# A change to a kernel

A Trainium2 kernel in raw Bass. Each change is traced through the code before it is run; then its result is given, and at the end why.

## The inputs

From the reference program:

~~~python
D_MODEL = 1024
BATCH = 1
SEQ = 256
DEPTH = 2
HEAD_DIM = 64
ROT_DIM = HEAD_DIM // 4
ROPE_THETA = 500000.0
EPS = 1e-6
NEG = -1e30
FORCE_SCORE = 1e9
Q_BLOCK = 128
DSA_HEADS = 8
DSA_WIDTH = DSA_HEADS * HEAD_DIM
DSA_KV_RANK = 128
IDX_HEADS = 4
IDX_DIM = 64
DSA_TOPK_MAX = 256
POOL_GROUPS = 4
POOL_WINDOWS = (2, 4, 8, 16)
POOL_WIDTH = 512
POOL_GDIM = POOL_WIDTH // POOL_GROUPS
NSA_HEADS = 8
NSA_KV_HEADS = 2
NSA_REP = NSA_HEADS // NSA_KV_HEADS
NSA_WIDTH = NSA_HEADS * HEAD_DIM
NSA_KV_COLS = 2 * NSA_KV_HEADS * HEAD_DIM
CMP_LEN = 32
CMP_STRIDE = 16
CMP_HIDDEN = 128
SEL_BLOCK = 64
SEL_N = 8
WINDOW = 256
D_FF = 2816
IN_SPLITS = (
    DSA_WIDTH,
    DSA_KV_RANK,
    IDX_HEADS * IDX_DIM,
    IDX_DIM,
    IDX_HEADS,
    POOL_WIDTH,
    NSA_WIDTH,
    NSA_KV_COLS,
    NSA_KV_COLS,
    NSA_KV_COLS,
    NSA_HEADS * 3,
    3 * D_MODEL,
)
N_IN = sum(IN_SPLITS)
kernel_name = "hybrid_dsa_pool_nsa_macaron"
_drawn_inputs = setup_inputs
def setup_inputs(seed: int = 0) -> dict:
    key = jax.random.key(seed)
    ks = jax.random.split(key, 32)
    def nrm(k, shape, scale):
        return jax.random.normal(k, shape, jnp.float32) * scale
    def gain(k, shape):
        return 1.0 + 0.05 * jax.random.normal(k, shape, jnp.float32)
    L, D, F = DEPTH, D_MODEL, D_FF
    start = jax.random.randint(ks[1], (BATCH, 1), 0, 1024)
    positions = (start + jnp.arange(SEQ, dtype=jnp.int32)[None, :]).astype(jnp.int32)
    return {
        "x": nrm(ks[0], (BATCH, SEQ, D), 1.0),
        "positions": positions,
        "ffn1_norm": gain(ks[2], (L, D)),
        "ffn1_gate": nrm(ks[3], (L, D, F), D ** -0.5),
        "ffn1_up": nrm(ks[4], (L, D, F), D ** -0.5),
        "ffn1_down": nrm(ks[5], (L, F, D), F ** -0.5),
        "mix_norm": gain(ks[6], (L, D)),
        "w_in": nrm(ks[7], (L, D, N_IN), D ** -0.5),
        "dsa_kv_norm": gain(ks[8], (L, DSA_KV_RANK)),
        "dsa_w_ukv": nrm(ks[9], (L, DSA_KV_RANK, 2 * HEAD_DIM), DSA_KV_RANK ** -0.5),
        "pool_w": nrm(ks[10], (L, POOL_GROUPS, POOL_GDIM, POOL_GDIM), POOL_GDIM ** -0.5),
        "pool_scale": gain(ks[11], (L, POOL_WIDTH)),
        "nsa_cmp_pos": nrm(ks[12], (L, 2, CMP_LEN, HEAD_DIM), 0.02),
        "nsa_cmp_w1": nrm(ks[13], (L, 2, CMP_LEN * HEAD_DIM, CMP_HIDDEN), (CMP_LEN * HEAD_DIM) ** -0.5),
        "nsa_cmp_w2": nrm(ks[14], (L, 2, CMP_HIDDEN, HEAD_DIM), CMP_HIDDEN ** -0.5),
        "proj_a": nrm(ks[15], (L, DSA_WIDTH, D), DSA_WIDTH ** -0.5),
        "proj_b": nrm(ks[16], (L, POOL_WIDTH, D), POOL_WIDTH ** -0.5),
        "proj_c": nrm(ks[17], (L, NSA_WIDTH, D), NSA_WIDTH ** -0.5),
        "w_out": nrm(ks[18], (L, D, D), D ** -0.5),
        "ffn2_norm": gain(ks[19], (L, D)),
        "ffn2_gate": nrm(ks[20], (L, D, F), D ** -0.5),
        "ffn2_up": nrm(ks[21], (L, D, F), D ** -0.5),
        "ffn2_down": nrm(ks[22], (L, F, D), F ** -0.5),
        "final_norm": gain(ks[23], (D,)),
    }
def setup_inputs(seed=0):
    import zlib
    import numpy as np
    out = dict(_drawn_inputs(seed))
    spreads = {}
    factors = {'dsa_kv_norm': 4.217, 'nsa_cmp_pos': 8.0}
    for name, (base, spread) in spreads.items():
        noise = np.random.default_rng([zlib.crc32(name.encode()), seed]).standard_normal(out[name].shape)
        drawn = base * np.exp(spread * noise) if base else spread * noise
        out[name] = __import__('jax').numpy.asarray(drawn.astype(out[name].dtype))
    for name, factor in factors.items():
        out[name] = (out[name] * factor).astype(out[name].dtype)
    return out
~~~

## The kernel

This version passes the check below. Parts that the changes do not touch are left out, as marked.

~~~python
import math
from contextlib import ExitStack
import numpy as np
import concourse.bass as bass
from concourse import mybir
F32 = mybir.dt.float32
F32R = mybir.dt.float32r
I32 = mybir.dt.int32
ALU = mybir.AluOpType
ACT = mybir.ActivationFunctionType
AX = mybir.AxisListType
P = 128
L, S, D, F = 2, 256, 1024, 2816
TOKS = S // P
KT = D // P
HD, HALF_ROT = 64, 8
EPS = 1e-6
NEG = -1e30
TAKEN = -3e38
THETA = 500000.0
TOPK = min(256, S // 4)
N_CMP = (S - 32) // 16 + 1
WINDOWS = (2, 4, 8, 16)
DMA_SCRATCH = 4096
ALLOCATED = DMA_SCRATCH + 4 * 32
ALIGN = 8192
UNIT = 2048
RING = 3
CREDIT = RING
PARTS = 2
PART = UNIT // PARTS
FCH = 256
FI = F // FCH
FFN_UNITS = 3 * FI
MIX_UNITS = 33
LAYER_UNITS = 2 * FFN_UNITS + MIX_UNITS
assert FFN_UNITS % RING == 0 and MIX_UNITS % RING == 0
PAD_UNITS = RING
C_CKV, C_IK, C_IW, C_GATE = 0, 128, 192, 196
C_S = 220
C_IQ, C_KVC, C_KVS, C_KVW, C_QN, C_QD, C_U = 220, 476, 732, 988, 1244, 1756, 2268
ZC = 2780
Z_CHUNKS = 6
CHUNKS = 12
W_G1, W_GM, W_G2, W_KVG, W_PSC, W_POS = 0, 8, 16, 24, 25, 29
W_UKV, W_POOL, W_W2 = 61, 189, 701
W_SMALL = 829
W1C = 2 * 16 * P
K_ID, K_FREQ = 0, 128
KC_FIRST = K_FREQ + HALF_ROT
K_CB, K_CMPB, K_VALID, K_BAND = (KC_FIRST + o for o in (0, 256, 288, 290))
BAND0 = P + max(WINDOWS)
BANDC = BAND0 + P
KC = K_BAND + len(WINDOWS) * BANDC
def _nsa(qt):
    return [("sel", qt, 0), ("sel", qt, 1), ("win", qt, 0), ("win", qt, 1), ("cmp", qt, 0)]
BATCHES = _nsa(0) + _nsa(1) + [("dsa", qt, g) for qt in range(2) for g in range(2)]
NB = len(BATCHES)
BANK_END = {("nsa", 0): 5, ("nsa", 1): 10, ("dsa", 0): 12, ("dsa", 1): 14}
LEAD = 2
WARM_UP = 16
def keys_of(b):
    kind, qt, _ = BATCHES[b]
    return N_CMP if kind == "cmp" else P * (qt + 1)
def heads_of(b):
    return 8 if BATCHES[b][0] == "cmp" else 4
def turns_of(b):
    kind, qt, _ = BATCHES[b]
    if kind == "cmp":
        return [[(h, 0) for h in range(grp, 8, 2)] for grp in range(2)]
    return [[(h, kb) for h in (0, 2, 1, 3)] for kb in range(qt + 1)]
def turn_names(b):
    return [f"p{b}_{j}" for j in range(len(turns_of(b)))]
def turn_order():
    names = ["ckv", "kv", "ik", "iq", "kd", "kvc", "ksw", "qn0", "qn1", "hid", "qd0", "qd1", "gelt", "cmpo"]
    extra = {0: ["band0"], 1: ["band1"], 2: ["yb0"], 3: ["yb1"]}
    for k in range(12):
        names += turn_names(k) + extra.get(k, [])
    names += turn_names(12) + turn_names(13) + ["mg0", "mg1", "mg2", "mg3"]
    return names
TURNS = turn_order()
TURN_AT = {n: i for i, n in enumerate(TURNS)}
PER_BANK = [len(TURNS[0::2]), len(TURNS[1::2])]
def trunk(nc, x_in, pos_in, stream, small_in, w1_in, const_in, final_in, out):
    ctx = ExitStack()
    with ctx:
        def sb(name, shape, dt=F32):
            return ctx.enter_context(nc.sbuf_tensor(name, shape, dt))
        def sem(name):
            return ctx.enter_context(nc.semaphore(name))
# ... lines 91 to 102 left out
        gates = sb("gates", [P, TOKS, 3 * D])
        gain = z[:, 0, 0:D]
# ... lines 105 to 127 left out
        sm = sb("sm", [P, 1024])
        probs = [sb("probs0", [P, 1024]), sb("probs1", [P, 1024])]
        pT = sb("pT", [P, 8, P])
        work = sb("work", [P, TOKS, S])
        top8 = sb("top8", [P, TOKS, 8])
        trig = sb("trig", [P, 2, TOKS, 16])
        cos16, sin16 = trig[:, 0], trig[:, 1]
        rot = sb("rot", [P, 2, TOKS, 8, 16])
        stat = sb("stat", [P, 64])
        ss, ms, msh, rs, t0, t1, rs_half, rs_sq = (stat[:, 2 * i : 2 * i + 2] for i in range(8))
        sskv, kms, kmsh, rkv, kt0, kt1 = (stat[:, 16 + 2 * i : 18 + 2 * i] for i in range(6))
        unread = stat[:, 28:29]
        posf = stat[:, 30:32]
        negmax = stat[:, 32:40]
        rowmax = stat[:, 40:48]
        sums = [stat[:, 48 + 8 * i : 56 + 8 * i] for i in range(2)]
        sig = sb("sig", [P, TOKS, 24])
        fac = sb("fac", [P, 8])
        windows = sm[:, :].rearrange("p (y k g n) -> p y k g n", y=2, k=16, g=2)
        ROWS = 2 * 16
        hid_v, hid_t, hid_odd = (oacc[0 : 2 * ROWS, P * i : P * (i + 1)] for i in range(3))
        gelT = oacc[:, 0 : 2 * ROWS].rearrange("p (y n) -> p y n", y=2)
        kcT = sb("kcT", [P, 16])
        vc = ikd[:, 0, :, :]
        posi = sb("posi", [P, TOKS], I32)
        ang = rot[:, 0, :, :, :].rearrange("p t h d -> p (t h d)")[:, 0 : 5 * 16].rearrange("p (s t f) -> p s t f", s=5, t=TOKS)
        def bank(name):
            return ctx.enter_context(nc.psum_tensor(name, [P, 512], F32))
        G = [bank("G0"), bank("G1")]
        T = [bank("T0"), bank("T1")]
        SC = [bank("SC0"), bank("SC1")]
        O = [bank("O0"), bank("O1")]
        ACC = [[SC[0], SC[1]], [O[0], O[1]]]
# ... lines 161 to 168 left out
        small_in_sem = sem("small_in_sem")
        w1_in_sem = sem("w1_in_sem")
        final_in_sem = sem("final_in_sem")
        x_up = sem("x_up")
# ... lines 173 to 175 left out
        squares_done = sem("squares_done")
# ... lines 177 to 195 left out
        negmax_done = sem("negmax_done")
        exp_done = sem("exp_done")
        weighed = sem("weighed")
        roped = sem("roped")
        kv_squares = sem("kv_squares")
        gate_tanh = sem("gate_tanh")
        shifted = sem("shifted")
        windows_done = sem("windows_done")
        gelu_inner = sem("gelu_inner")
        gelu_tanh = sem("gelu_tanh")
        gelu_done = sem("gelu_done")
        merged_done = sem("merged_done")
        out_ready = sem("out_ready")
        out_sent = sem("out_sent")
        dve_step = sem("dve_step")
        pool_step = sem("pool_step")
        block = ctx.enter_context(nc.Block())
        class Steps:
            def __init__(self, eng, s):
                self.eng, self.s, self.n = eng, s, 0
            def restart(self):
                self.eng.sem_clear(self.s)
                self.n = 0
            def then(self, ins, between=None):
                ins.then_inc(self.s, 1)
                self.n += 1
                if between:
                    between()
                self.eng.wait_ge(self.s, self.n)
        def filled(l, name):
            return l * len(TURNS) + TURN_AT[name] + 1
        def wait_drained(eng, l, *names, opening=None):
            last = [0, 0]
            for i in map(TURN_AT.get, names):
                last[i % 2] = max(last[i % 2], i // 2 + 1)
            if opening is not None:
                i = TURN_AT[opening]
                last[i % 2] = max(last[i % 2], i // 2)
            for b in range(2):
                if last[b]:
                    eng.wait_ge(t_drained[b], l * PER_BANK[b] + last[b])
        def turn_bank(name):
            return T[TURN_AT[name] % 2]
        def mark_drained(ins, name):
            ins.then_inc(t_drained[TURN_AT[name] % 2], 1)
        def ffn_base(l, occ):
            return l * LAYER_UNITS + occ * (FFN_UNITS + MIX_UNITS)
        def mix_base(l):
            return l * LAYER_UNITS + FFN_UNITS
        def unit_value(l, n):
            return l * LAYER_UNITS + n + 1 + CREDIT
        def part_value(n, part, base=0):
            return base * PARTS + (n * PARTS + part + 1 + CREDIT * PARTS)
        OPENING = [(0, 0), (1, 0), (0, 1), (1, 1)]
        def wait_g(eng, l, f):
            if f == 1 or f % 2 == 0 and f != 2:
                eng.wait_ge(g_filled, l * 20 + (f + 1) // 2 + 1)
            else:
                n = 0 if f == 2 else f - 1 if f < 24 else 23 + (f - 25) // 2 if f < 36 else 30 + (f - 37)
                eng.wait_ge(unit_used, unit_value(l, FFN_UNITS + n))
        BY_HALF = [(0, 0), (1, 0), (0, 1), (1, 1)]
        def lift_of(l, which):
            return l * 3 + which
        def after(l, occ):
            return (l + 1, 0) if occ else (l, 1)
        LIFT_GAIN = [W_G1, W_GM, W_G2]
        LIFT_LEAD = [3, 11, 3]
        LIFT_NEEDS = [[1, 2, 3, 4], [1, 2, 3, 4], [1, 3, 3, 4]]
        MERGED_ORDER = BY_HALF
        @block.sync
        def _(sp):
            def load_unit(j, n):
                sp.dma_start(raw[j][:, :], stream[n, :, :].rearrange("u p n -> p (u n)")).then_inc(raw_in[j], 16)
            x_v = x_in.rearrange("(t p) d -> p t d", p=P)
            sp.dma_start(x[:, 0, :], x_v[:, 0, :]).then_inc(x_in_sem[0], 16)
            sp.dma_start(const[:, 0:KC_FIRST], const_in[:, 0:KC_FIRST]).then_inc(first_const_in_sem, 16)
            load_unit(0, slice(0, 1))
            sp.dma_start(small[:, :], small_in[0, :, :]).then_inc(small_in_sem, 16)
            load_unit(1, slice(1, 2))
            sp.dma_start(x[:, 1, :], x_v[:, 1, :]).then_inc(x_in_sem[1], 16)
            load_unit(2, slice(2, 3))
            sp.dma_start(const[:, KC_FIRST:KC], const_in[:, KC_FIRST:KC]).then_inc(const_in_sem, 16)
            n_units = L * LAYER_UNITS + PAD_UNITS
            with sp.Fori(1, n_units // RING) as r:
                for j in range(RING):
                    sp.wait_ge(hi_done, r * RING * PARTS + (j + 1) * PARTS)
                    sp.wait_ge(lo_done, r * RING * PARTS + (j + 1) * PARTS)
                    load_unit(j, bass.ds(r * RING + j, 1))
            for j in range(1, RING):
                sp.wait_ge(raw_in[j], n_units // RING * 16)
            sp.wait_ge(x_up, 4 * (3 * L))
            sp.dma_start(gain, final_in.partition_broadcast(P)).then_inc(final_in_sem, 16)
            out_v = out.rearrange("(t p) d -> p t d", p=P)
            for tok in range(TOKS):
                for half in range(2):
                    sl = slice(half * 512, half * 512 + 512)
                    sp.wait_ge(out_ready, 2 * tok + half + 1)
                    sp.dma_start(out_v[:, tok, sl], x[:, tok, sl]).then_inc(out_sent, 16)
            sp.wait_ge(out_sent, 16 * 2 * TOKS)
        @block.gpsimd
        def _(pool):
            pool.dma_start(posi[:, :], pos_in).then_inc(pos_in_sem, 16)
            for tok in range(TOKS):
                pool.wait_ge(x_in_sem[tok], 16)
                pool.nop().then_inc(x_up, 2)
            steps = Steps(pool, pool_step)
            def series_term(n):
                return (-1.0) ** (n // 2) / float(math.factorial(n))
            def rope(cols, heads, last):
                v = cols.rearrange("p t (h d) -> p t h d", d=HD)
                c = cos16[:, :, :].unsqueeze(2).to_broadcast([P, TOKS, heads, 16])
                s = sin16[:, :, :].unsqueeze(2).to_broadcast([P, TOKS, heads, 16])
                a, b = rot[:, 0, :, 0:heads, :], rot[:, 1, :, 0:heads, :]
                pool.tensor_tensor(a, v[:, :, :, 0:16], c, ALU.mult)
                pool.tensor_tensor(b[:, :, :, 0:8], v[:, :, :, 8:16], s[:, :, :, 0:8], ALU.mult)
                steps.then(pool.tensor_tensor(b[:, :, :, 8:16], v[:, :, :, 0:8], s[:, :, :, 8:16], ALU.mult))
                o = pool.tensor_tensor(v[:, :, :, 0:16], a, b, ALU.add)
                if last:
                    o.then_inc(roped, 1)
                else:
                    steps.then(o)
# ... lines 317 to 352 left out
            for l in range(L):
# ... lines 354 to 376 left out
                for gg in range(4):
                    y_, g = gg // 2, gg % 2
                    for ko in range(2):
                        k = slice(8 * ko, 8 * ko + 8)
                        tokens = kvcT[:, gg, 16 * ko : 16 * ko + 16 * N_CMP].rearrange(
                            "p (n k two) -> p k n two", k=8, two=2)[:, :, :, 0]
                        posn = small[:, W_POS + 16 * y_ + 8 * ko : W_POS + 16 * y_ + 8 * ko + 8]
                        ins = pool.tensor_tensor(
                            windows[:, y_, k, g, 0:N_CMP], tokens, posn.unsqueeze(2).to_broadcast([P, 8, N_CMP]), ALU.add)
                for y_ in range(2):
                    ins = pool.memset(windows[:, y_, :, :, N_CMP:16], 0.0)
                ins.then_inc(windows_done, 1)
                pool.wait_ge(gz_drained, l * 24 + 10)
                pool.wait_ge(roped, l * 8 + 7)
                rope(z[:, :, C_QD : C_QD + 512], 8, True)
                pool.wait_ge(roped, l * 8 + 8)
        @block.scalar
        def _(act):
            def round_unit(s):
                for c in range(0, UNIT, PART):
                    act.activation(whi[s][:, c : c + PART], raw[s][:, c : c + PART], ACT.Copy).then_inc(hi_done, 1)
            def split(l, at, u):
                n = at + u
                s = n % RING
                act.wait_ge(raw_in[s], (l * (LAYER_UNITS // RING) + n // RING + 1) * 16)
                act.wait_ge(unit_used, l * LAYER_UNITS + (n + 1))
                round_unit(s)
            def split_in_loop(l, i, at, u):
                n = at + u
                s = n % RING
                act.wait_ge(raw_in[s], (l * (LAYER_UNITS // RING) + i + n // RING + 1) * 16)
                act.wait_ge(unit_used, l * LAYER_UNITS + i * RING + (n + 1))
                round_unit(s)
            def lift(l, which, tok):
                v = lift_of(l, which)
                if which == 0 and tok == 0:
                    act.wait_ge(small_in_sem, (l + 1) * 16)
                for half in range(2):
                    act.wait_ge(xt_filled, v * 4 + 2 * tok + half + 1)
                    for k in range(4):
                        g = LIFT_GAIN[which] + half * 4 + k
                        act.activation(
                            xhi[:, half * 4 + k, tok * P : (tok + 1) * P], T[half][:, k * P : (k + 1) * P],
                            ACT.Copy, scale=small[:, g : g + 1],
                        ).then_inc(xhi_done, 1)
            def square(v, tok):
                if tok:
                    act.wait_ge(x_up, (v + 1) * 4)
                    act.wait_ge(squares_done, v * 2 + 1)
                act.activation(
                    probs[0][:, :], x[:, tok, :], ACT.Square, accum_out=ss[:, tok : tok + 1]
                ).then_inc(squares_done, 1)
            def ffn(l, occ):
                o = l * 2 + occ
                at = occ * (FFN_UNITS + MIX_UNITS)
# ... lines 432 to 438 left out
                def swish(g, tok, last_unit):
                    if tok:
                        act.wait_ge(unit_used, last_unit + 1 + CREDIT)
                    else:
                        act.wait_ge(gu_filled, g + 1)
                    act.activation(tg[:, tok, :], G[tok][:, 0:FCH], ACT.Tanh, scale=rs_half[:, tok : tok + 1]).then_inc(
                        tanh_done, 1
                    )
                def round_h(n, j, turned):
                    act.wait_ge(ht_filled, n)
                    act.activation(hThi[j].rearrange("p k t -> p (k t)"), turned, ACT.Copy).then_inc(ht_hi_done, 1)
                by_dve = hT.rearrange("p k t -> p (k t)")
                act.wait_ge(rstd_done, lift_of(l, 2 * occ) + 1)
                if occ == 0:
                    act.wait_ge(merged_done, l * 4 + 1)
# ... lines 454 to 457 left out
                else:
                    act.wait_ge(xlo_done, (lift_of(l, 2) + 1) * 16)
                    act.dma_start(
                        small[:, :], small_in[bass.ds(l + 1, 1), :, :].rearrange("l p n -> p (l n)")
                    ).then_inc(small_in_sem, 16)
                swish(o * FI, 0, None)
                split(l, at, 3)
# ... lines 465 to 489 left out
            def mixer(l):
                at = FFN_UNITS
                act.wait_ge(rstd_done, lift_of(l, 1) + 1)
                def drain_z(f):
                    c, tok = OPENING[f] if f < 4 else (f // 2, f % 2)
                    wait_g(act, l, f)
                    lo, hi = (0, C_S) if c == 0 else (C_S + (c - 1) * 512, C_S + c * 512)
                    act.activation(
                        z[:, tok, lo:hi], G[f % 2][:, 0 : hi - lo], ACT.Copy, scale=rs[:, tok : tok + 1]
                    ).then_inc(gz_drained, 1)
                def drain_gate(c, tok):
                    wait_g(act, l, 2 * c + tok)
                    o = (c - Z_CHUNKS) * 512
                    act.activation(
                        gates[:, tok, o : o + 512], G[tok][:, :], ACT.Tanh, scale=rs_half[:, tok : tok + 1]
                    ).then_inc(gz_drained, 1)
                def drain(name, dst, src, **kw):
                    act.wait_ge(t_filled, filled(l, name))
                    mark_drained(act.activation(dst, src, kw.pop("func", ACT.Copy), **kw), name)
                def relu(qt):
                    n = P * (qt + 1)
                    act.wait_ge(s_filled, l * (NB + 2) + qt + 1)
                    if qt:
                        act.wait_ge(index_summed, l * 2 + 1)
                    rl = sm[:, 0 : 4 * n].rearrange("p (a b n) -> p a b n", a=2, b=2)
                    for half in range(2):
                        ins = act.activation(
                            rl[:, :, half, :], SC[half][:, 0 : 2 * n].rearrange("p (a n) -> p a n", a=2),
                            ACT.Relu, scale=1.0 / 16,
                        )
                    ins.then_inc(s_drained, 1)
                def exps(b):
                    n, nh = keys_of(b), heads_of(b)
                    w = 16 if n == N_CMP else n
                    act.wait_ge(negmax_done, l * NB + b + 1)
                    if b >= 2:
                        act.wait_ge(t_filled, filled(l, turn_names(b - 2)[-1]))
                    for hh in range(nh):
                        ins = act.activation(
                            probs[b % 2][:, hh * w : hh * w + n], sm[:, hh * w : hh * w + n], ACT.Exp,
                            scale=0.125, bias=negmax[:, hh : hh + 1], accum_out=sums[b % 2][:, hh : hh + 1],
                        )
                    ins.then_inc(exp_done, 1)
                def drain_probs(b):
                    if b:
                        act.wait_ge(values_done, l * NB + b)
                    rows = N_CMP if BATCHES[b][0] == "cmp" else P
                    for j, name in enumerate(turn_names(b)):
                        n = len(turns_of(b)[j])
                        drain(
                            name, pT[0:rows, 4 * j : 4 * j + n, :].rearrange("p b q -> p (b q)"),
                            turn_bank(name)[0:rows, 0 : n * P],
                        )
                def split_y(name, dst, ks):
                    tok = MERGED_ORDER[int(name[-1])][0]
                    act.wait_ge(t_filled, filled(l, name))
                    act.activation(
                        dst[:, ks : ks + 4, tok * P : (tok + 1) * P],
                        turn_bank(name)[:, :].rearrange("p (k t) -> p k t", k=4), ACT.Copy,
                    ).then_inc(t_hi_done, 1)
                def split_mg(j):
                    split_y(f"mg{j}", xhi, 4 * MERGED_ORDER[j][1])
                def split_o(branch, tok, dst, ks):
                    act.wait_ge(values_done, l * NB + BANK_END[branch, tok])
                    act.activation(
                        dst[:, ks : ks + 4, tok * P : (tok + 1) * P],
                        O[tok][:, :].rearrange("p (k t) -> p k t", k=4), ACT.Copy,
                    ).then_inc(t_hi_done, 1)
# ... lines 558 to 560 left out
                for tok in range(TOKS):
# ... lines 562 to 565 left out
                    ).then_inc(kv_squares, 1)
                act.activation(sig[:, :, :], z[:, :, C_GATE : C_GATE + 24], ACT.Tanh, scale=0.5).then_inc(gate_tanh, 1)
                split(l, at, 3)
                split(l, at, 4)
# ... lines 570 to 600 left out
                act.wait_ge(gelu_inner, l + 1)
                act.activation(hid_t, hid_t, ACT.Tanh, scale=0.7978845608028654).then_inc(gelu_tanh, 1)
                split(l, at, 11)
                drain_z(10)
# ... lines 605 to 665 left out
                split(l, at, 34)
                square(lift_of(l, 2), 0)
                square(lift_of(l, 2), 1)
                lift(l, 2, 1)
                split(l, at, 35)
            act.nop().then_inc(hi_done, CREDIT * PARTS)
            act.wait_ge(raw_in[0], 16)
            act.wait_ge(unit_used, 1)
            round_unit(0)
            for l in range(L):
                ffn(l, 0)
                mixer(l)
                ffn(l, 1)
            for tok in range(TOKS):
                act.wait_ge(x_up, 12 * L + 2 * tok + 2)
                square(3 * L, tok)
            act.wait_ge(small_in_sem, (L + 1) * 16)
        @block.vector
        def _(dve):
            steps = Steps(dve, dve_step)
            def split(l, at, u):
                n = at + u
                for part in range(PARTS):
                    dve.wait_ge(hi_done, part_value(n, part, l * LAYER_UNITS))
                    subtract_hi(n % RING, part)
            def split_in_loop(l, i, at, u):
                n = at + u
                for part in range(PARTS):
                    dve.wait_ge(hi_done, part_value(n, part, l * LAYER_UNITS + i * RING))
                    subtract_hi(n % RING, part)
            def subtract_hi(s, part):
                c = slice(part * PART, (part + 1) * PART)
                dve.tensor_tensor(
                    wlo[s][:, c], raw[s][:, c], whi[s][:, c].bitcast(F32), ALU.subtract
                ).then_inc(lo_done, 1)
            def rsqrt(sumsq, m, mh, r, a, b, n, between=None):
                def then(ins):
                    steps.then(ins, between)
                then(dve.tensor_scalar(m, sumsq, 1.0 / n, EPS, ALU.mult, ALU.add))
                dve.tensor_scalar(r.bitcast(I32), m.bitcast(I32), -0.5, float(0x5F3759DF), ALU.mult, ALU.add)
                then(dve.tensor_scalar(mh, m, -0.5, None, ALU.mult))
                for _ in range(3):
                    then(dve.tensor_tensor(a, r, r, ALU.mult))
                    then(dve.tensor_tensor(b, a, mh, ALU.mult))
                    then(dve.scalar_tensor_tensor(r, b, 1.5, r, ALU.add, ALU.mult))
            def lift_tile(l, which, tok, kt):
                if kt % 4 == 0:
                    dve.wait_ge(xhi_done, lift_of(l, which) * 16 + tok * 8 + kt + 4)
                sl = slice(tok * P, (tok + 1) * P)
                g = LIFT_GAIN[which] + kt
                dve.scalar_tensor_tensor(
                    xlo[:, kt, sl], T[kt // 4][:, kt % 4 * P : (kt % 4 + 1) * P], small[:, g : g + 1],
                    xhi[:, kt, sl].bitcast(F32), ALU.mult, ALU.subtract,
                ).then_inc(xlo_done, 1)
            def lift_first(l, which):
                if which == 0:
                    dve.wait_ge(small_in_sem, (l + 1) * 16)
                for kt in range(KT):
                    lift_tile(l, which, 0, kt)
            def lift_second(l, which):
                steps.restart()
                dve.wait_ge(squares_done, lift_of(l, which) * 2 + 2)
                order = iter([None] * LIFT_LEAD[which] + list(range(KT)))
                def between():
                    kt = next(order, None)
                    if kt is not None:
                        lift_tile(l, which, 1, kt)
                rsqrt(ss, ms, msh, rs, t0, t1, D, between)
                dve.tensor_scalar(rs_half, rs, 0.5, None, ALU.mult)
                dve.tensor_tensor(rs_sq, rs, rs, ALU.mult).then_inc(rstd_done, 1)
                for kt in order:
                    if kt is not None:
                        lift_tile(l, which, 1, kt)
            def ffn(l, occ):
# ... lines 740 to 746 left out
                def swiglu(g, tok, chain):
                    dve.wait_ge(tanh_done, g * 2 + tok + 1)
                    chain(dve.scalar_tensor_tensor(h[:, tok, :], tg[:, tok, :], 1.0, G[tok][:, 0:FCH], ALU.add, ALU.mult))
                    dve.scalar_tensor_tensor(
                        h[:, tok, :], h[:, tok, :], rs_sq[:, tok : tok + 1], G[tok][:, FCH : 2 * FCH], ALU.mult, ALU.mult
                    ).then_inc(h_done, 1)
                def turn_h(g):
                    dve.wait_ge(h_done, g * 2 + 2)
                    blocks = h.rearrange("p t (k c j) -> p t k c j", k=2, c=4)
                    turned = hT.rearrange("p k (t r i) -> p t k r i", t=TOKS, r=4)
                    for r in range(4):
                        for c in range(4):
                            ins = dve.transpose(
                                turned[32 * c : 32 * c + 32, :, :, r, :], blocks[32 * r : 32 * r + 32, :, :, c, :])
                    ins.then_inc(ht_filled, 1)
                def rest_of_h(n, j, turned):
                    dve.wait_ge(ht_hi_done, n)
                    dve.tensor_tensor(
                        hTlo[j].rearrange("p k t -> p (k t)"), turned,
                        hThi[j].rearrange("p k t -> p (k t)").bitcast(F32), ALU.subtract,
                    ).then_inc(ht_lo_done, 1)
                by_dve = hT.rearrange("p k t -> p (k t)")
                def x_update(tok):
                    if tok:
                        dve.wait_ge(unit_used, unit_value(l, at + FFN_UNITS - 1))
                    else:
                        dve.wait_ge(acc_done, o + 1)
                    for half in range(2):
                        sl = slice(half * 512, half * 512 + 512)
                        dve.scalar_tensor_tensor(
                            x[:, tok, sl], ACC[tok][half][:, :], 0.25, x[:, tok, sl], ALU.mult, ALU.add
                        ).then_inc(x_up, 1)
                steps.restart()
                dve.wait_ge(rstd_done, lift_of(l, 2 * occ) + 1)
                swiglu(o * FI, 0, steps.then)
                split(l, at, 3)
# ... lines 783 to 797 left out
                last = FI - 1
                steps.restart()
                dve.wait_ge(ht_filled, o * FI + last)
                swiglu(o * FI + last, 0, steps.then)
                split(l, at, 3 * last + 2)
                swiglu(o * FI + last, 1, steps.then)
                split(l, at, 3 * last + 3)
                rest_of_h(o * FI + FI, 1, T[0][:, :])
                if (l, occ) != (L - 1, 1):
                    m, which = after(l, occ)
                    split(l, at, FFN_UNITS + 1)
                    x_update(0)
                    lift_first(m, which)
                    x_update(1)
                    split(l, at, FFN_UNITS + 2)
                    lift_second(m, which)
                else:
                    x_update(0)
                    x_update(1)
            def mixer(l):
                at = FFN_UNITS
                then = steps.then
                def index_scores(qt):
                    n = P * (qt + 1)
                    dve.wait_ge(s_drained, l * (NB + 2) + qt + 1)
                    w = work[:, qt, 0:n]
                    for hh in range(4):
                        r = sm[:, hh * n : (hh + 1) * n]
                        iw = z[:, qt, C_IW + hh : C_IW + hh + 1]
                        if hh == 0:
                            then(dve.tensor_scalar(w, r, iw, None, ALU.mult))
                        else:
                            ins = dve.scalar_tensor_tensor(w, r, iw, w, ALU.mult, ALU.add)
                            if hh == 3:
                                ins.then_inc(index_summed, 1)
                                dve.wait_ge(index_summed, l * 2 + qt + 1)
                            else:
                                then(ins)
                    then(dve.tensor_tensor(w, w, const[:, K_CB + S - n : K_CB + S], ALU.add))
                def topk_round():
                    for qt in range(2):
                        ins = dve.max(top8[:, qt, :], work[:, qt, 0 : P * (qt + 1)])
                    then(ins)
                    for qt in range(2):
                        w = work[:, qt, 0 : P * (qt + 1)]
                        ins = dve.match_replace(w, top8[:, qt, :], w, TAKEN)
                    then(ins)
                def selection_bias():
                    for qt in range(2):
                        w = work[:, qt, 0 : P * (qt + 1)]
                        ins = dve.tensor_scalar(w, w, 0.5 * TAKEN, NEG, ALU.is_ge, ALU.mult)
                    then(ins)
                    for qt in range(2):
                        n = P * (qt + 1)
                        w = work[:, qt, 0:n]
                        ins = dve.tensor_tensor(w, w, const[:, K_CB + S - n : K_CB + S], ALU.min)
                    then(ins)
# ... lines 855 to 893 left out
                def split_o(n_hi, tok, dst_hi, dst_lo, ks):
                    dve.wait_ge(t_hi_done, l * 10 + n_hi)
                    sl = slice(tok * P, (tok + 1) * P)
                    dve.tensor_tensor(
                        dst_lo[:, ks : ks + 4, sl], O[tok][:, :].rearrange("p (k t) -> p k t", k=4),
                        dst_hi[:, ks : ks + 4, sl].bitcast(F32), ALU.subtract).then_inc(o_drained, 1)
                def split_y(name, n_hi, dst_hi, dst_lo, ks):
                    tok = MERGED_ORDER[int(name[-1])][0]
                    dve.wait_ge(t_hi_done, l * 10 + n_hi)
                    sl = slice(tok * P, (tok + 1) * P)
                    mark_drained(dve.tensor_tensor(
                        dst_lo[:, ks : ks + 4, sl], turn_bank(name)[:, :].rearrange("p (k t) -> p k t", k=4),
                        dst_hi[:, ks : ks + 4, sl].bitcast(F32), ALU.subtract), name)
                def gated(b_, branch, half, tok):
# ... lines 908 to 912 left out
                    total = gates[:, tok, D + half * 512 : D + half * 512 + 512]
                    dve.scalar_tensor_tensor(own, own, 1.0, G[tok][:, :], ALU.add, ALU.mult).then_inc(gp_drained, 1)
                    dve.wait_ge(gp_drained, l * 12 + f - 24 + 1)
                    if b_:
# ... lines 917 to 950 left out
                dve.wait_ge(gelu_tanh, l + 1)
                dve.scalar_tensor_tensor(hid_t, hid_t, 1.0, hid_v, ALU.add, ALU.mult).then_inc(gelu_done, 1)
                mask_and_max(0)
                split(l, at, 12)
# ... lines 955 to 998 left out
                def split_mg(j):
                    split_y(f"mg{j}", 7 + j, xhi, xlo, 4 * MERGED_ORDER[j][1])
# ... lines 1001 to 1009 left out
                split_mg(3)
                def x_update(half, tok):
                    sl = slice(half * 512, half * 512 + 512)
                    wait_g(dve, l, 36 + 2 * half + tok)
                    dve.scalar_tensor_tensor(
                        x[:, tok, sl], G[tok][:, :], 0.5, x[:, tok, sl], ALU.mult, ALU.add
                    ).then_inc(x_up, 1)
                x_update(0, 0)
                split(l, at, 32)
                x_update(0, 1)
                split(l, at, 33)
                x_update(1, 0)
                lift_first(l, 2)
                split(l, at, 34)
                x_update(1, 1)
                lift_second(l, 2)
                split(l, at, 35)
            dve.nop().then_inc(lo_done, CREDIT * PARTS)
            dve.nop().then_inc(merged_done, 1)
            for part in range(PARTS):
                dve.wait_ge(hi_done, part_value(0, part))
                subtract_hi(0, part)
            for l in range(L):
                steps.restart()
                ffn(l, 0)
                mixer(l)
                ffn(l, 1)
            dve.wait_ge(squares_done, 6 * L + 2)
            rsqrt(ss, ms, msh, rs, t0, t1, D)
            dve.wait_ge(final_in_sem, 16)
            for tok in range(TOKS):
                for half in range(2):
                    sl = slice(half * 512, half * 512 + 512)
                    dve.scalar_tensor_tensor(
                        x[:, tok, sl], x[:, tok, sl], rs[:, tok : tok + 1], gain[:, sl], ALU.mult, ALU.mult
                    ).then_inc(out_ready, 1)
        @block.tensor
        def _(pe):
            def mm3(o, ahi, alo, bhi, blo, first, last):
                pe.matmul(o, ahi, bhi, start=first, stop=False)
                pe.matmul(o, ahi, blo, start=False, stop=False)
                return pe.matmul(o, alo, bhi, start=False, stop=last)
            def wait_part(l, n, part):
                pe.wait_ge(lo_done, part_value(n, part, l * LAYER_UNITS))
            def lift(l, which, tok, half):
                v, j = lift_of(l, which), 2 * tok + half
                pe.wait_ge(x_up, v * 4 + LIFT_NEEDS[which][j])
                if tok:
                    pe.wait_ge(xlo_done, v * 16 + 4 * (j - 1))
                for k in range(4):
                    c = half * 512 + k * P
                    ins = pe.transpose(T[half][:, k * P : (k + 1) * P], x[:, tok, c : c + P], ident)
                ins.then_inc(xt_filled, 1)
            def wait_lifted(l, which, tok, kt):
                pe.wait_ge(xlo_done, lift_of(l, which) * 16 + tok * 8 + kt + 1)
            def gemm_half(o, tok, hi, lo, k0, s, n, first, last, unit=None, before=None):
                for k in range(4):
                    if unit and k % 2 == 0:
                        unit(k // 2)
                    if before:
                        before(k0 + k)
                    sl = slice(tok * P, (tok + 1) * P)
                    ins = mm3(
                        o[:, 0:n], hi[:, k0 + k, sl], lo[:, k0 + k, sl], whi[s][:, k * n : (k + 1) * n],
                        wlo[s][:, k * n : (k + 1) * n], first and k == 0, last and k == 3,
                    )
                return ins
            def ffn(l, occ):
# ... lines 1078 to 1083 left out
                def gate_up(i, tok, peeled=False):
# ... lines 1085 to 1088 left out
                    for a in range(2):
# ... lines 1090 to 1092 left out
                        def unit(part):
                            pe.wait_ge(lo_done, part_value(slot + a, part, base))
                        def lifted(kt):
                            wait_lifted(l, which, tok, kt)
                        ins = gemm_half(
                            G[tok], tok, xhi, xlo, 4 * a, (slot + a) % RING, 512, a == 0, a == 1,
                            unit=None if tok else unit, before=lifted if peeled else None)
                        if tok and a == 0:
                            ins.then_inc(unit_used, 1)
                    ins.then_inc(unit_used if tok else gu_filled, 1)
                def turn_h(n):
                    pe.wait_ge(h_done, n * 2)
                    for k in range(2):
                        for tok in range(TOKS):
                            ins = pe.transpose(
                                T[0][:, k * S + tok * P : k * S + (tok + 1) * P], h[:, tok, k * P : (k + 1) * P], ident)
                    ins.then_inc(ht_filled, 1)
                def down(n, base, u, first=False, between=None, turn=None):
                    s, j = u % RING, 1 if between else 0
                    pe.wait_ge(ht_lo_done, n)
                    for tok in range(TOKS):
                        sl = slice(tok * P, (tok + 1) * P)
                        for half in range(2):
                            if between:
                                between(tok, half)
                            if turn is not None and tok and half == 0:
                                turn_h(turn)
                            for k in range(2):
                                if tok == 0 and half == 0:
                                    pe.wait_ge(lo_done, part_value(u, k, base))
                                c = k * D + half * 512
                                ins = mm3(
                                    ACC[tok][half][:, :], hThi[j][:, k, sl], hTlo[j][:, k, sl], whi[s][:, c : c + 512],
                                    wlo[s][:, c : c + 512], first and k == 0, between is not None and k == 1,
                                )
                        if tok:
                            ins.then_inc(unit_used, 1)
                        elif between:
                            ins.then_inc(acc_done, 1)
                def lift_between(tok, half):
                    if (l, occ) != (L - 1, 1) and tok and half:
                        m, nxt = after(l, occ)
                        lift(m, nxt, 0, 0)
                        lift(m, nxt, 0, 1)
                gate_up(0, 0, peeled=True)
                gate_up(0, 1, peeled=True)
                gate_up(1, 0)
                gate_up(1, 1)
# ... lines 1141 to 1150 left out
            def mixer(l):
# ... lines 1152 to 1174 left out
                def unit_gemm(g, u, hi, lo, k0, tok, first, last):
                    def unit(part):
                        wait_part(l, at + u, part)
                    return gemm_half(
                        G[g], tok, hi, lo, k0, (at + u) % RING, 512, first, last, unit=None if tok else unit)
                def open_turn(name, *needs):
                    wait_drained(pe, l, *needs, opening=name)
                    return turn_bank(name)
                def turn(name, tiles, rows=P):
                    t = open_turn(name)
                    for n, src in enumerate(tiles):
                        ins = pe.transpose(t[0:rows, n * P : (n + 1) * P], src, ident)
                    ins.then_inc(t_filled, 1)
                def scores(si, qT, kT_, pairs, qt, n):
                    if si:
                        pe.wait_ge(s_drained, l * (NB + 2) + si)
                    for j, pr in enumerate(pairs):
                        for half in range(2):
                            rows = slice(half * HD, (half + 1) * HD)
                            ins = pe.matmul(
                                SC[half][:, j * n : (j + 1) * n], qT[rows, pr, qt * P : (qt + 1) * P], kT_[rows, 0:n],
                                start=True, stop=True)
                    ins.then_inc(s_filled, 1)
                def batch_scores(b):
                    kind, qt, g = BATCHES[b]
                    if b == 0:
                        wait_drained(pe, l, "qn0", "qn1", "ksw")
                    if kind == "cmp" and qt == 0:
                        wait_drained(pe, l, "cmpo")
                    if kind == "dsa" and qt == 0 and g == 0:
                        wait_drained(pe, l, "qd0", "qd1", "kd")
                    qT = qdT if kind == "dsa" else qnT
                    keys = {"sel": kswT[:, 0, :], "win": kswT[:, 1, :], "cmp": kcT, "dsa": kdT}[kind]
                    pairs = range(4) if kind == "cmp" else range(2 * g, 2 * g + 2)
                    scores(b + 2, qT, keys, pairs, qt, keys_of(b))
                def batch_turn(b):
                    n = keys_of(b)
                    w = 16 if n == N_CMP else n
                    bw = min(n, P)
                    pe.wait_ge(weighed, l * NB + b + 1)
                    for j, name in enumerate(turn_names(b)):
                        turn(
                            name,
                            [probs[b % 2][:, hh * w + kb * P : hh * w + kb * P + bw] for hh, kb in turns_of(b)[j]],
                            rows=bw)
# ... lines 1220 to 1244 left out
                def wait_roped(n):
                    pe.wait_ge(roped, l * 8 + n)
                def pairs_of(col, n):
                    return [z[:, tok, col + P * pr : col + P * (pr + 1)] for pr in n for tok in range(TOKS)]
# ... lines 1249 to 1343 left out
                def project(b_, half, hi, lo, k0, toks=range(TOKS)):
                    for tok in toks:
                        f = 24 + 4 * b_ + 2 * half + tok
                        if f < 26:
                            pe.wait_ge(gz_drained, l * 24 + f - 1)
                        else:
                            pe.wait_ge(gp_drained, l * 12 + f - 25)
                        ins = unit_gemm(tok, 23 + 2 * b_ + half, hi, lo, k0, tok, True, True)
                        ins.then_inc(unit_used if tok else g_filled, 1)
# ... lines 1353 to 1364 left out
                def turn_mg(j):
                    tok, half = MERGED_ORDER[j]
                    pe.wait_ge(merged_done, l * 4 + j + 2)
                    turn(f"mg{j}", [gates[:, tok, D + half * 512 + k * P : D + half * 512 + (k + 1) * P] for k in range(4)])
# ... lines 1369 to 1373 left out
                for n in range(2):
                    for tok in range(TOKS):
# ... lines 1376 to 1378 left out
                        else:
                            pe.wait_ge(x_up, lift_of(l, 2) * 4 + f - 37)
                        for a in range(2):
                            u = 29 + 2 * n + a
# ... lines 1383 to 1399 left out
IN_SPLITS = (512, 128, 256, 64, 4, 512, 512, 256, 256, 256, 24, 3072)
PAIRED = [0, 4, 1, 5, 2, 6, 3, 7]
def _tiles(w):
    k, n = w.shape
    return w.reshape(k // P, P, n).transpose(1, 0, 2).reshape(P, -1)
def _ffn_units(gate, up, down):
    units = []
    def gu(i):
        c = slice(i * FCH, (i + 1) * FCH)
        w = np.concatenate([gate[:, c], up[:, c]], axis=1)
        units.extend([_tiles(w[:512]), _tiles(w[512:])])
    def dn(i):
        units.append(_tiles(down[i * FCH : (i + 1) * FCH]))
# ... lines 1413 to 1458 left out
def kernel(x, positions, ffn1_norm, ffn1_gate, ffn1_up, ffn1_down, mix_norm, w_in,
# ... lines 1460 to 1495 left out
    for name, v in arrays.items():
        arrays[name] = v = np.ascontiguousarray(v)
        args.append(nc.dram_tensor(name, v.shape, mybir.dt.from_np(v.dtype), kind="ExternalInput").ap())
    args.append(nc.dram_tensor("out", (S, D), F32, kind="ExternalOutput").ap())
# ... lines 1500 to 1503 left out
~~~

## The check

Each version is built for the chip and then run in the instruction-level simulator with its race detector on. The run must end, and the outputs must be finite and agree with the reference within bounds. A version can fail by a data race, a semaphore race, a deadlock, NaN or inf, wrong values, a read of memory that it has not written, or a refusal by the build. The simulator fills memory that was never written with NaN and refuses most reads of bytes that still belong to an earlier tile.

## Change 1, to the kernel above

~~~diff
--- before.py
+++ after.py
@@ -138,6 +138,8 @@
         sskv, kms, kmsh, rkv, kt0, kt1 = (stat[:, 16 + 2 * i : 18 + 2 * i] for i in range(6))
         unread = stat[:, 28:29]
         posf = stat[:, 30:32]
+        ss_rest, ms_part = kt0, kt1
+        scaled = gates[:, :, 0:D]
         negmax = stat[:, 32:40]
         rowmax = stat[:, 40:48]
         sums = [stat[:, 48 + 8 * i : 56 + 8 * i] for i in range(2)]
@@ -205,7 +207,10 @@
         gelu_tanh = sem("gelu_tanh")
         gelu_done = sem("gelu_done")
         merged_done = sem("merged_done")
-        out_ready = sem("out_ready")
+        last_half_done = sem("last_half_done")
+        gained = sem("gained")
+        last_rstd_done = sem("last_rstd_done")
+        out_ready = [sem(f"out_ready{i}") for i in range(TOKS)]
         out_sent = sem("out_sent")
         dve_step = sem("dve_step")
         pool_step = sem("pool_step")
@@ -286,11 +291,10 @@
             sp.wait_ge(x_up, 4 * (3 * L))
             sp.dma_start(gain, final_in.partition_broadcast(P)).then_inc(final_in_sem, 16)
             out_v = out.rearrange("(t p) d -> p t d", p=P)
-            for tok in range(TOKS):
-                for half in range(2):
-                    sl = slice(half * 512, half * 512 + 512)
-                    sp.wait_ge(out_ready, 2 * tok + half + 1)
-                    sp.dma_start(out_v[:, tok, sl], x[:, tok, sl]).then_inc(out_sent, 16)
+            for tok, half in ((1, 0), (0, 0), (1, 1), (0, 1)):
+                sl = slice(half * 512, half * 512 + 512)
+                sp.wait_ge(out_ready[tok], half + 1)
+                sp.dma_start(out_v[:, tok, sl], scaled[:, tok, sl]).then_inc(out_sent, 16)
             sp.wait_ge(out_sent, 16 * 2 * TOKS)
         @block.gpsimd
         def _(pool):
@@ -390,6 +394,11 @@
                 pool.wait_ge(roped, l * 8 + 7)
                 rope(z[:, :, C_QD : C_QD + 512], 8, True)
                 pool.wait_ge(roped, l * 8 + 8)
+            pool.wait_ge(final_in_sem, 16)
+            for half in range(2):
+                sl = slice(half * 512, half * 512 + 512)
+                pool.wait_ge(x_up, 12 * L + half + 1)
+                pool.tensor_tensor(scaled[:, 0, sl], x[:, 0, sl], gain[:, sl], ALU.mult).then_inc(gained, 1)
         @block.scalar
         def _(act):
             def round_unit(s):
@@ -676,10 +685,21 @@
                 ffn(l, 0)
                 mixer(l)
                 ffn(l, 1)
+            act.wait_ge(small_in_sem, (L + 1) * 16)
             for tok in range(TOKS):
-                act.wait_ge(x_up, 12 * L + 2 * tok + 2)
-                square(3 * L, tok)
-            act.wait_ge(small_in_sem, (L + 1) * 16)
+                for half in range(2):
+                    sums_to = (ss, ss_rest)[half][:, tok : tok + 1]
+                    act.wait_ge(x_up, 12 * L + 2 * tok + half + 1)
+                    if tok or half:
+                        act.wait_ge(squares_done, 6 * L + 2 * tok + half)
+                    act.activation(
+                        probs[0][:, 0:512], x[:, tok, half * 512 : half * 512 + 512], ACT.Square, accum_out=sums_to
+                    ).then_inc(squares_done, 1)
+            act.wait_ge(last_rstd_done, 1)
+            for half in range(2):
+                sl = slice(half * 512, half * 512 + 512)
+                act.wait_ge(gained, half + 1)
+                act.activation(scaled[:, 0, sl], scaled[:, 0, sl], ACT.Copy, scale=rs[:, 0:1]).then_inc(out_ready[0], 1)
         @block.vector
         def _(dve):
             steps = Steps(dve, dve_step)
@@ -811,9 +831,6 @@
                     x_update(1)
                     split(l, at, FFN_UNITS + 2)
                     lift_second(m, which)
-                else:
-                    x_update(0)
-                    x_update(1)
             def mixer(l):
                 at = FFN_UNITS
                 then = steps.then
@@ -1034,15 +1051,39 @@
                 ffn(l, 0)
                 mixer(l)
                 ffn(l, 1)
-            dve.wait_ge(squares_done, 6 * L + 2)
-            rsqrt(ss, ms, msh, rs, t0, t1, D)
-            dve.wait_ge(final_in_sem, 16)
+            steps.restart()
             for tok in range(TOKS):
                 for half in range(2):
                     sl = slice(half * 512, half * 512 + 512)
+                    dve.wait_ge(last_half_done, 2 * tok + half + 1)
                     dve.scalar_tensor_tensor(
-                        x[:, tok, sl], x[:, tok, sl], rs[:, tok : tok + 1], gain[:, sl], ALU.mult, ALU.mult
-                    ).then_inc(out_ready, 1)
+                        x[:, tok, sl], ACC[tok][half][:, :], 0.25, x[:, tok, sl], ALU.mult, ALU.add
+                    ).then_inc(x_up, 1)
+                    if tok:
+                        if half == 0:
+                            dve.wait_ge(final_in_sem, 16)
+                        dve.wait_ge(x_up, 12 * L + 2 * tok + half + 1)
+                        dve.tensor_tensor(scaled[:, tok, sl], x[:, tok, sl], gain[:, sl], ALU.mult).then_inc(gained, 1)
+            dve.wait_ge(squares_done, 6 * L + 3)
+            steps.then(dve.tensor_scalar(ms_part, ss, 1.0 / D, EPS, ALU.mult, ALU.add))
+            dve.wait_ge(squares_done, 6 * L + 4)
+            steps.then(dve.scalar_tensor_tensor(ms, ss_rest, 1.0 / D, ms_part, ALU.mult, ALU.add))
+            dve.tensor_scalar(rs.bitcast(I32), ms.bitcast(I32), -0.5, float(0x5F3759DF), ALU.mult, ALU.add)
+            steps.then(dve.tensor_scalar(msh, ms, -0.5, None, ALU.mult))
+            for n in range(3):
+                for tok in range(TOKS):
+                    r, b = rs[:, tok : tok + 1], t1[:, tok : tok + 1]
+                    ins = dve.scalar_tensor_tensor(b, r, msh[:, tok : tok + 1], r, ALU.mult, ALU.mult)
+                steps.then(ins)
+                ins = dve.scalar_tensor_tensor(rs, t1, 1.5, rs, ALU.add, ALU.mult)
+                if n < 2:
+                    steps.then(ins)
+            ins.then_inc(last_rstd_done, 1)
+            dve.wait_ge(last_rstd_done, 1)
+            dve.wait_ge(gained, 4)
+            for half in range(2):
+                sl = slice(half * 512, half * 512 + 512)
+                dve.tensor_scalar(scaled[:, 1, sl], scaled[:, 1, sl], rs[:, 1:2], None, ALU.mult).then_inc(out_ready[1], 1)
         @block.tensor
         def _(pe):
             def mm3(o, ahi, alo, bhi, blo, first, last):
@@ -1109,6 +1150,7 @@
                     ins.then_inc(ht_filled, 1)
                 def down(n, base, u, first=False, between=None, turn=None):
                     s, j = u % RING, 1 if between else 0
+                    very_last = between is not None and (l, occ) == (L - 1, 1)
                     pe.wait_ge(ht_lo_done, n)
                     for tok in range(TOKS):
                         sl = slice(tok * P, (tok + 1) * P)
@@ -1125,6 +1167,10 @@
                                     ACC[tok][half][:, :], hThi[j][:, k, sl], hTlo[j][:, k, sl], whi[s][:, c : c + 512],
                                     wlo[s][:, c : c + 512], first and k == 0, between is not None and k == 1,
                                 )
+                            if very_last:
+                                ins.then_inc(last_half_done, 1)
+                        if very_last:
+                            continue
                         if tok:
                             ins.then_inc(unit_used, 1)
                         elif between:
~~~

### Trace

1. The hunks in order.
 - Names: `ss_rest, ms_part = kt0, kt1` (`stat` columns 24:26 and 26:28) and `scaled = gates[:, :, 0:D]`.
 - Semaphores: `last_half_done`, `gained` and `last_rstd_done` are new; `out_ready` becomes a list of two.
 - Sync: the output DMAs read `scaled`, in the order (1,0), (0,0), (1,1), (0,1).
 - GpSimd: two new multiplies of `x[:, 0]` by `gain` into `scaled[:, 0]`, each incrementing `gained`.
 - ScalarE: the `small_in_sem` wait moves up; four half squares follow; then two scalings of `scaled[:, 0]`.
 - VectorE: the last FFN's `x_update` pair goes; a tail does the update per half, `scaled[:, 1]`, the reciprocal root and the last scaling.
 - TensorE: `very_last` increments `last_half_done` four times and skips `unit_used` and `acc_done`.

2. Do the aliases collide with live bytes? `sskv` starts at column 16, so `kt0` is 24:26 and `kt1` is 26:28, below `unread` at 28. They serve the kv norm inside the mixer. ScalarE's first write of `ss_rest` follows `x_up` 26, raised by VectorE long after its last kv-norm step. `ss` is 0:2, `ms` 2:4, `msh` 4:6, `rs` 6:8 and `t1` 10:12, so nothing in the tail overlaps.
 For `gates[:, :, 0:D]`, the final merged turns read `D + half * 512`, the middle third. The first third is a gate input that VectorE rewrites before the output projection. The body of `gated` is partly left out. The printed `merged_done` wait precedes the turns, whose results feed the matmuls before the mixer's `x_up` increments. Those uses end before 24.

3. TensorE: do the removed increments starve anyone? In `down`, the last call gives (0,0), (0,1), (1,0), (1,1) one increment each, on the third matmul of k = 1. The Trainium skill states that matmuls start and complete in program order, so a value of n covers the first n accumulators.
 `acc_done` was awaited by `x_update(0)`, and the last unit's `unit_used` by `x_update(1)`; both calls are gone for this FFN. Could ScalarE still need that count for a pad unit? The unit at `FFN_UNITS` waits for the unit three before it, 30, not 32. Sync waits by itself for `raw_in[1]` and `raw_in[2]`, which fits pads 1 and 2 being loaded but not consumed. ScalarE's FFN lines are partly left out, so this is not taken further. No printed wait needs either missing increment.
 `ACC[0]` is `SC[0]`, `SC[1]` and `ACC[1]` is `O[0]`, `O[1]`. VectorE therefore reads one bank while TensorE writes another.

4. `x_up` by number, L = 2. GpSimd contributes 4, and five updates of 4 bring it to 24 = 12L. The tail raises 25, 26 (token 0) and 27, 28 (token 1). GpSimd waits for 25 and 26, ScalarE for 25 to 28, and VectorE for its own 27 and 28. `x` is not overwritten afterwards, so these reads are ordered. `gain` is loaded after `x_up` 24, and both multiplying engines wait for `final_in_sem` 16 first.

5. `squares_done`: six lifts of two squares give 12. The half squares give 13 (token 0 half 0), 14, 15 (token 1 half 0) and 16. ScalarE waits for 13, 14 and 15 before each reuse of `probs[0][:, 0:512]`. VectorE waits for 15 before reading `ss`, whose columns are written at 13 and 15, and for 16 before `ss_rest`, written at 14 and 16. The counts match.

6. The root: `ms_part = ss/D + EPS`, then `ms = ss_rest/D + ms_part`. Each round forms `t1 = rs * msh * rs` for tokens 0 and 1, then `rs = (t1 + 1.5) * rs`, with `msh = -0.5 ms`. That is the same Newton step as `rsqrt`, three times. Each dependent step waits through `steps.then`, and the third waits on `last_rstd_done`. `steps.restart()` follows a chain whose waits VectorE has already passed. The values are right if the inputs are.

7. Operands: GpSimd touches only `x`, `gain` and `scaled`, all SBUF. VectorE's update has one PSUM input, `ACC[tok][half]`. ScalarE's `scale=rs[:, 0:1]` is a per-partition pointer. All are legal.

8. `gained` has two producers. GpSimd does `pool.tensor_tensor(scaled[:, 0, sl], ...).then_inc(gained, 1)` twice, and VectorE does `dve.tensor_tensor(scaled[:, tok, sl], ...).then_inc(gained, 1)` twice with tok = 1. Is there an order between them? GpSimd's half 0 needs `x_up` 25 and its half 1 needs 26. VectorE's first needs `last_half_done` 3 and `x_up` 27, its second 28. Nothing makes VectorE wait for GpSimd before `dve.wait_ge(gained, 4)`, which follows all four increments and is safe.

9. Which value does ScalarE wait for? `act.wait_ge(gained, half + 1)`: 1, then 2, meant as GpSimd's first and second halves of token 0. Before that comes `act.wait_ge(last_rstd_done, 1)`. Does it order GpSimd? `last_rstd_done` comes from VectorE's last Newton step, after `squares_done` 16, and ScalarE's squares wait only on `x_up`, `squares_done` and `small_in_sem`. No GpSimd increment lies on that path.
 It does place VectorE's own two `gained` increments earlier in VectorE's stream. When ScalarE reaches the wait, `gained` can already be 2 from `scaled[:, 1]` alone, and both waits, for 1 and for 2, pass with GpSimd's count at zero. Conversely, if GpSimd is early, its increments only raise the same count further. GpSimd's increments are not needed there.

10. Consequence on the data: ScalarE's in-place `act.activation(scaled[:, 0, sl], scaled[:, 0, sl], ...)` is then not ordered after GpSimd's write of those bytes. By likely timing GpSimd, released at 25 and 26, finishes before the Newton chain, so values may come out right. The Trainium skill treats engines as independent processors synchronised only by semaphores, so elapsed time is no order. The wait is reached before the unprotected read.

11. The stores: `out_ready[0]` is raised only by ScalarE and `out_ready[1]` only by VectorE, each 1 then 2 by half. Sync's waits `half + 1` match the half being sent. `out_sent` is awaited only at its full 64.

12. Weighing. The tail's arithmetic, counts and banks hold. The one fault is `gained`, shared by GpSimd and VectorE with no order between them, and waited on by ScalarE at 1 and 2, where VectorE's increments suffice. It holds on every schedule as a missing order. The data race on `scaled[:, 0]` follows from it and comes later. The forecast is a semaphore race at `gained`, with a reported data race as the second possibility.

Verdict before the run: it fails with a semaphore race (chance of passing: 4 in 100).

### Result

The version failed with a data race.

~~~text
RaceCondition: Single-core race (core 0)
READ(gates) without proper synchronization with prior op WRITE(gates) which is Pool instruction #153, but this READ is only synchronized with Pool instructions through #152.
Prior Instruction I-377 :  PL TensorTensor wait:S[x_up]>=25 out=[dt.float32@gates_set:[[6144, 128], [1, 512]]] in=[dt.float32@x_set:[[2048, 128], [1, 512]], dt.float32@z_set:[[5560, 128], [1, 512]]] op=AluOpType.mult  update:S[gained]++1
Current Instruction I-1669 : ACT Activation wait:S[gained]>=1 out=[dt.float32@gates_set:[[6144, 128], [1, 512]]] in=[dt.float32@gates_set:[[6144, 128], [1, 512]], 0, dt.float32@stat_set+6:[[64, 128], [1, 1]], 0] func=ActivationFunctionType.Copy  update:S[out_ready0]++1
~~~

## Trying a fix

Steps 8 to 10 found this fault. Activation I-1669 passes `S[gained]>=1` on VectorE's increments, so its read of `gates` is ordered only through Pool #152, not after Pool #153, I-377. The second half has the same gap. GpSimd's products need their own semaphore.

~~~diff
--- before.py
+++ after.py
@@ -209,5 +209,5 @@
         merged_done = sem("merged_done")
         last_half_done = sem("last_half_done")
-        gained = sem("gained")
+        gained = [sem(f"gained{i}") for i in range(TOKS)]
         last_rstd_done = sem("last_rstd_done")
         out_ready = [sem(f"out_ready{i}") for i in range(TOKS)]
@@ -399,5 +399,5 @@
                 sl = slice(half * 512, half * 512 + 512)
                 pool.wait_ge(x_up, 12 * L + half + 1)
-                pool.tensor_tensor(scaled[:, 0, sl], x[:, 0, sl], gain[:, sl], ALU.mult).then_inc(gained, 1)
+                pool.tensor_tensor(scaled[:, 0, sl], x[:, 0, sl], gain[:, sl], ALU.mult).then_inc(gained[0], 1)
         @block.scalar
         def _(act):
@@ -699,5 +699,5 @@
             for half in range(2):
                 sl = slice(half * 512, half * 512 + 512)
-                act.wait_ge(gained, half + 1)
+                act.wait_ge(gained[0], half + 1)
                 act.activation(scaled[:, 0, sl], scaled[:, 0, sl], ACT.Copy, scale=rs[:, 0:1]).then_inc(out_ready[0], 1)
         @block.vector
@@ -1064,5 +1064,5 @@
                             dve.wait_ge(final_in_sem, 16)
                         dve.wait_ge(x_up, 12 * L + 2 * tok + half + 1)
-                        dve.tensor_tensor(scaled[:, tok, sl], x[:, tok, sl], gain[:, sl], ALU.mult).then_inc(gained, 1)
+                        dve.tensor_tensor(scaled[:, tok, sl], x[:, tok, sl], gain[:, sl], ALU.mult).then_inc(gained[tok], 1)
             dve.wait_ge(squares_done, 6 * L + 3)
             steps.then(dve.tensor_scalar(ms_part, ss, 1.0 / D, EPS, ALU.mult, ALU.add))
@@ -1081,5 +1081,5 @@
             ins.then_inc(last_rstd_done, 1)
             dve.wait_ge(last_rstd_done, 1)
-            dve.wait_ge(gained, 4)
+            dve.wait_ge(gained[1], 2)
             for half in range(2):
                 sl = slice(half * 512, half * 512 + 512)
~~~

`gained[0]` rises only on GpSimd, so ScalarE's waits for 1 and 2 name the two halves of token 0. `gained[1]` rises only on VectorE, whose wait for 2 covers both products it scales; token 0 needs nothing from it. The new risks are small: one more semaphore, and a second fault behind the first, such as a left-out wait on the removed `unit_used` increment. The other printed counts hold, so a pass is likely. Chance of passing: 88 in 100.

The patched version passed the check.

The pass confirms that a separate count for GpSimd's products closes the order for both halves of token 0, though the patched version was not run on a chip. It cures the fault. VectorE's last scaling no longer waits for GpSimd, which it never needed, since it touches only token 1. The arithmetic and the split of work stay as the change set them. The five hunks were tested only together.

## Why change 1 failed

The rule, from the code and the message: a count orders a read after a write only if it cannot be reached before that write is complete.

Before the change one VectorE instruction multiplied by both `rs` and `gain`, and only VectorE raised `out_ready`, so no product passed from one engine to another.

A chip would be exposed too: the Trainium skill's architecture page calls engines independent and unsynchronised access a real hazard. ScalarE could scale old bytes, or GpSimd overwrite the scaled ones. GpSimd's early release makes that unlikely in time, but nothing excludes it (not run).

The trace in hindsight. Step 12 chose the wrong report. Steps 8 to 10 had found the pair, the shared counter and the unordered read, but step 12 forecast a semaphore race on the ground, given in step 10, that the wait "is reached before the unprotected read". Coming first in the code did not make it a fault: ScalarE has already waited for `last_rstd_done`, which VectorE raises after both of its `gained` increments, so those two always meet the waits for 1 and 2.

Two producers on one semaphore are not refused as such: in the passing kernel `x_up` is raised by GpSimd's `pool.nop()` and by VectorE, and `t_drained` is marked from both ScalarE and VectorE. An increment that a wait did not count is safe when it is ordered after the wait, or after the increments that the wait counted. GpSimd's increments have neither order against VectorE's two, but ScalarE's wait for `last_rstd_done` already covers VectorE's two, so the waits at `gained` were not ambiguous and showed nothing of GpSimd's writes. The run reported the access which those waits leave uncovered.

The counts of steps 4 and 5 (`x_up` 24 to 28, `squares_done` 12 to 16) hold, and so do the `stat` columns of step 2. The patched version keeps all of them and passes.

To carry over. When a change lets two engines raise one semaphore for different bytes, check for each waiter whether its count can be reached, through the other engine's increments, before the write it needs is complete. If it can, because the waiter is already ordered after the other engine's increments, as ScalarE is here through `last_rstd_done`, and nothing else orders the access behind that wait after the write, expect a data race there.
